# A change to a kernel

A Trainium2 kernel in raw Bass. Each change is traced through the code before it is run; then its result is given, and at the end why.

## The inputs

From the reference program:

~~~python
D_MODEL = 1024
BATCH = 1
SEQ = 128
DEPTH = 2
DEC_BATCH = 1
DEC_SEQ = 256
PAST_LEN = 128
GRID_W = 64
CHUNK = 128
QBLOCK = 128
WINDOW = 128
ROPE_THETA = 10000.0
EPS = 1e-6
NEG_INF = -1e30
A_WIDTH = 512
A_GROUPS = 4
A_GDIM = A_WIDTH // A_GROUPS
B_HEADS = 8
B_KV_HEADS = 2
B_GROUP = B_HEADS // B_KV_HEADS
B_HEAD_DIM = 64
B_WIDTH = B_HEADS * B_HEAD_DIM
B_SCALE = B_HEAD_DIM ** -0.5
EVEN_IN = 2 * A_WIDTH + B_WIDTH + 2 * B_KV_HEADS * B_HEAD_DIM
EVEN_SPLIT = (A_WIDTH, 2 * A_WIDTH, 2 * A_WIDTH + B_WIDTH, 2 * A_WIDTH + B_WIDTH + B_KV_HEADS * B_HEAD_DIM)
C_HEADS = 16
C_Q_LORA = 384
C_KV_LORA = 256
C_NOPE = 64
C_ROPE = 32
C_QK = C_NOPE + C_ROPE
C_V = 64
C_SCALE = C_QK ** -0.5
ODD_IN = C_Q_LORA + C_KV_LORA + C_ROPE
N_GROUPS = 4
EXPERTS_PER_GROUP = 8
N_EXPERTS = N_GROUPS * EXPERTS_PER_GROUP
TOP_K = 2
D_EXPERT = 256
kernel_name = "hybrid_diffusion_prefix_trunk_step"
f32 = jnp.float32
~~~

The reference program's inputs, by name, type and shape:

~~~text
x_prompt: float32 [1, 128, 1024]
x_sample: float32 [1, 256, 1024]
cache_l0_k: float32 [1, 128, 2, 64]
cache_l0_v: float32 [1, 128, 2, 64]
cache_l1_ckv: float32 [1, 128, 256]
cache_l1_kpe: float32 [1, 128, 32]
c: float32 [1, 1024]
c_ctx: float32 [1024]
l0_g_norm1: float32 [1024]
l0_g_norm2: float32 [1024]
l0_w_ada: float32 [1024, 6144]
l0_b_ada: float32 [6144]
l0_w_in: float32 [1024, 1792]
l0_g_vnorm: float32 [512]
l0_w_s: float32 [4, 128, 128]
l0_b_s: float32 [4, 128]
l0_g_q: float32 [64]
l0_g_k: float32 [64]
l0_sink: float32 [8]
l0_w_o: float32 [1024, 1024]
l0_w_rg: float32 [1024, 4]
l0_b_rg: float32 [4]
l0_w_re: float32 [1024, 32]
l0_b_re: float32 [32]
l0_w1: float32 [32, 1024, 256]
l0_w3: float32 [32, 1024, 256]
l0_w2: float32 [32, 256, 1024]
l1_g_norm1: float32 [1024]
l1_g_norm2: float32 [1024]
l1_w_ada: float32 [1024, 6144]
l1_b_ada: float32 [6144]
l1_w_in: float32 [1024, 672]
l1_g_qa: float32 [384]
l1_w_uq: float32 [384, 1536]
l1_g_kva: float32 [256]
l1_w_ukv: float32 [256, 2048]
l1_g_q: float32 [96]
l1_g_k: float32 [96]
l1_w_o: float32 [1024, 1024]
l1_w_rg: float32 [1024, 4]
l1_b_rg: float32 [4]
l1_w_re: float32 [1024, 32]
l1_b_re: float32 [32]
l1_w1: float32 [32, 1024, 256]
l1_w3: float32 [32, 1024, 256]
l1_w2: float32 [32, 256, 1024]
~~~

## The kernel

This version passes the check below. Parts that the changes do not touch are left out, as marked.

~~~python
import math
from contextlib import ExitStack
import numpy as np
import concourse.bass as bass
from concourse import mybir
P = 128
D = 1024
KD = D // P
NT = 3
N_LAYERS = 2
EPS = 1e-6
NEG = -1e30
# ... lines 13 to 28 left out
NE = NG * EPG
# ... lines 30 to 45 left out
HEAD = 20
EARLY = (4, 5)
OVER_GROUP = HEAD - len(EARLY)
# ... lines 49 to 51 left out
LOOPED = HEAD // 4 - 1
def group(e):
    return e if e < EARLY[0] else e - 2 if e < HEAD else e - 1
# ... lines 55 to 61 left out
PAIRS = NE // 2
# ... lines 63 to 80 left out
    both = np.stack([x["c_ctx"].reshape(P, KD), x["c"].reshape(P, KD)], 1).reshape(P, 2 * KD)
# ... lines 82 to 126 left out
SEMS = """cond_in x_in con_in late_in rows_in ov_turns_sp ov_turns_pool v_out cache_in ring_full0 ring_full1 ring_full2 ring_full3 ring_full4 ring_full5
# ... lines 128 to 135 left out
 route_ready rows_ready h2_out idx_in_psum idx_ready xg_in0 xg_in1 gathered xT_ready silu_ready hh_ready hhT_in_psum
# ... lines 137 to 139 left out
def trunk(nc, A, O, Y, M, H, X):
# ... lines 141 to 143 left out
    with ctx:
        S = {name: ctx.enter_context(nc.semaphore(name)) for name in SEMS}
# ... lines 146 to 173 left out
        toki = sb("slot_tokens", PAIRS, dt=i32)
        ov_rows = sb("overflow_rows", 2, dt=i32)
        ps = ctx.enter_context(nc.psum_tensor("psum", [P, 8, 512], f32))
# ... lines 177 to 240 left out
        def pair(t, k):
# ... lines 242 to 299 left out
        def _(sp):
# ... lines 301 to 343 left out
            def block_of(e):
                return e // 2 + e % 2 * PAIRS
            def load_experts(l):
# ... lines 347 to 380 left out
                with sp.Fori(2, HEAD // 4 - 1) as i:
                    for u in range(4):
                        for n in range(3):
                            sp.wait_ge(S["up_done" if n < 2 else "down_done"], i * 4 + (l * NE + u - 1))
                            load_expert(l, i * 2 + ((u + 2) // 2 + u % 2 * PAIRS), u, n).then_inc(arrives(u, n), 16)
                for e in range(HEAD - 2, HEAD):
# ... lines 387 to 392 left out
                for e in range(HEAD, NE):
# ... lines 394 to 396 left out
            def overflow(l):
                sp.wait_ge(S["route_ready"], l + 1)
                count = sp.value_load(ovi[0:1, l, 15:16], min_val=0, max_val=OVER)
                sp.wait_ge(S["up_done"], l * NE + HEAD - 3)
                sp.wait_ge(S["down_done"], l * NE + HEAD - 3)
# ... lines 402 to 421 left out
            def load_pairs(l):
                for buf in range(2):
                    sp.wait_ge(S[f"y_out{buf}"], 16 * (l + 1) * PAIRS)
                for t in range(NT):
                    for k in range(2):
                        sp.dma_start(pair(t, k), Y[(k * NT + t) * P:(k * NT + t + 1) * P, :]).then_inc(S[f"pair_rows{t}"], 16)
# ... lines 428 to 477 left out
        def _(pe):
# ... lines 479 to 611 left out
                for t in range(NT):
                    last = nc.tensor.matmul(ps[0:SLOTS, 7, 8:10], rows_over[:, t, :], ov_numbers[:, t, :],
                                            start=t == 0, stop=t == NT - 1)
                return last
            def transpose_overflow():
                for k in range(KD):
                    last = nc.tensor.transpose(ps[:, k // 4, k % 4 * P:(k % 4 + 1) * P], xg_over[:, k * P:(k + 1) * P], ident)
                return last
            def up(par, mine, w1, w3):
                for k in range(KD):
                    for n, w in enumerate((w1, w3)):
                        last = nc.tensor.matmul(ps[64 * n:64 * n + 64, 2 + par, 0:DE], mine[:, k, :],
                                                part(w, k * DE, DE), start=k == 0, stop=k == KD - 1)
                return last
            def transpose_hh():
                for k in range(2):
                    last = nc.tensor.transpose(ps[:, 4, k * P:(k + 1) * P], hh[:, k * P:(k + 1) * P], ident)
                return last
            def down(par, w2):
                for k in range(2):
                    for n in range(2):
                        last = nc.tensor.matmul(ps[64 * n:64 * n + 64, 5 + par, :], hhT[:, par, k, :],
                                                part(w2, k * D + n * 512, 512),
                                                start=k == 0, stop=k == 1)
                return last
            def experts(l):
                base = l * NE
                def slot(g, n):
                    return (S_MOE[l] + 3 * g + n) % RING
                def matrix(g, n):
                    return early[g[0]][n] if isinstance(g, tuple) else ring[:, slot(g, n), :]
                def filled(g, n, i):
                    if isinstance(g, tuple):
                        if g[0] == EARLY[0]:
                            pe.wait_ge(S["early_in"], 48 * (l + 1))
                        else:
                            pe.wait_ge(S["early2_in"], 64 * (l + 1))
                    else:
                        pe.wait_ge(ring_full[slot(g, n)], i * 16 + 16 * ((U_MOE[l] + 3 * g + n) // RING + 1))
                def step(e, u, g, i, pair=None, ahead=True):
                    par = u % 2
                    pe.wait_ge(S["xT_ready"], e + (base + 2 - par))
                    for n in range(2):
                        filled(g, n, i)
                    up(par, xT[:, u // 2, :, par * SLOTS:(par + 1) * SLOTS], matrix(g, 0), matrix(g, 1)).then_inc(S["up_done"], 1)
                    if not ahead:
                        return
                    if par == 0:
                        pe.wait_ge(S["rows_ready"], pair + (l * PAIRS + 3))
                        slot_tokens(u // 2)
                    else:
                        buf = (u + 1) // 2 % 2
                        pe.wait_ge(S[f"xg_in{buf}"], pair * 8 + 16 * l * (7 + buf) + (16 if u == 1 else 8))
                        transpose_rows(buf)
                def down_step(e, u, g, i):
                    pe.wait_ge(S["hhT_ready"], e + (base + 1))
                    filled(g, 2, i)
                    pe.wait_ge(S["y_evac"], e + (base + 1))
                    down(u % 2, matrix(g, 2)).then_inc(S["down_done"], 1)
                def rest(e):
                    pe.wait_ge(S["hh_ready"], e + (base + 1))
                    transpose_hh().then_inc(S["hhT_in_psum"], 1)
                def place(e):
                    return e % 4, (e,) if e in EARLY else group(e) % 4, group(e) // 4
                pe.wait_ge(S["rows_ready"], l * PAIRS + 1)
                gather(0)
                pe.wait_ge(S["rows_ready"], l * PAIRS + 2)
                slot_tokens(0)
                slot_tokens(1)
                gather(1)
                step(0, *place(0), pair=0)
                rest(0)
                for e in range(1, EARLY[1] + 2):
                    step(e, *place(e), pair=e // 2)
                    down_step(e - 1, *place(e - 1))
                    rest(e)
                with pe.Fori(1, LOOPED) as i:
                    for u in range(4):
                        e = i * 4 + (u + 3)
                        step(e, (u + 3) % 4, (u + 1) % 4, i + (u + 1) // 4, pair=i * 2 + (u + 3) // 2)
# ... lines 692 to 701 stand in the diff
                overflow(l)
                for e in range(HEAD, NE):
                    step(e, *place(e), pair=e // 2, ahead=e + (4 if e % 2 == 0 else 1) < NE)
                    if e > HEAD:
                        down_step(e - 1, *place(e - 1))
                    rest(e)
                down_step(NE - 1, *place(NE - 1))
            def over_matrix(l, n):
                return ring[:, (S_MOE[l] + 3 * (OVER_GROUP % 4) + n) % RING, :]
            def overflow(l):
# ... lines 712 to 717 stand in the diff
                        overflow_tokens().then_inc(S[f"ov_pe_steps{l}"], 1)
                    pe.wait_ge(S[f"ov_x{l}"], b * 16 + 16)
                    transpose_overflow().then_inc(S[f"ov_pe_steps{l}"], 1)
                    pe.wait_ge(S[f"ov_dve_steps{l}"], b * 4 + 3)
                    pe.wait_ge(S[f"ov_w{l}"], b * 48 + 48)
                    up(0, xT_over, over_matrix(l, 0), over_matrix(l, 1)).then_inc(S[f"ov_pe_steps{l}"], 1)
                    pe.wait_ge(S[f"ov_dve_steps{l}"], b * 4 + 4)
                    transpose_hh().then_inc(S[f"ov_pe_steps{l}"], 1)
                    pe.wait_ge(S[f"ov_act_steps{l}"], b * 3 + 2)
                    down(0, over_matrix(l, 2)).then_inc(S[f"ov_pe_steps{l}"], 1)
                with pe.If(count > 0):
                    one(0)
                pe.end_ifs()
                with pe.If(count > 1):
                    with pe.Fori(1, OVER) as b:
                        with pe.If(b < count):
                            one(b)
                        pe.end_ifs()
                pe.end_ifs()
            def router(l):
                def logits(t):
                    wait_hT(2 * l + 1, t + 1)
                    for k in range(KD):
                        last = nc.tensor.matmul(ps[:, LOGITS_BANK[l], t * 36:(t + 1) * 36], h2T[:, t % 2, k, :],
                                                wr[:, l, k, :], start=k == 0, stop=k == KD - 1)
                    last.then_inc(S["logits_in_psum"], 1)
                logits(0)
                logits(1)
                transpose_h(2 * l + 1, hp, 2)
                logits(2)
                if l == 0:
                    transpose_modulation(1, 5)
                pe.wait_ge(S["picks_ready"], l + 1)
                nc.tensor.matmul(ps[:, 7, 0:4 * NE], con[:, C_TRI:C_TRI + P], picks, start=True, stop=False)
                for s in range(NT):
                    last = nc.tensor.matmul(ps[:, 7, (s + 1) * NE:4 * NE], ones[:, :], picks[:, 0:(NT - s) * NE],
                                            start=False, stop=s == NT - 1)
                last.then_inc(S["rank_in_psum"], 1)
            for n in range(KD // 2):
                ada_unit(0, n)
            pe.wait_ge(S["con_in"], 16)
            for t in range(NT):
                transpose_h(0, h3, t)
            for n in range(KD // 2, KD):
                ada_unit(0, n)
            transpose_modulation(0, 7)
            def modulated(k):
                pe.wait_ge(S["mod_dve"], k // 2 + 1)
                if k % 2:
                    pe.wait_ge(S["mod_act"], k // 2 + 1)
            def mix(t):
                if t == 0:
                    pe.wait_ge(S["kc_ready"], 1)
                pe.wait_ge(S["v_ready"], t + 1)
                if t:
                    pe.wait_ge(S["a_ready"], t)
                for g in range(A_GROUPS):
                    last = nc.tensor.matmul(ps[:, 6, g * P:(g + 1) * P], wsT[:, g, :],
                                            va[:, t, g * P:(g + 1) * P], start=True, stop=True)
                last.then_inc(S["mixed_in_psum"], 1)
            def project0(first, width, columns, signal):
                for k in range(KD):
                    if first == U_WIN_QK and k in (3, 5, 7):
                        mix(k // 2 - 1)
                    unit = first + k // 2
                    arrived(unit)
                    if first == U_WIN_UV:
                        modulated(k)
                    for t in range(NT):
                        for n, (c0, c1) in enumerate(columns):
                            at = k % 2 * width
                            last = nc.tensor.matmul(ps[:, 2 * t + n, 0:c1 - c0], hT[:, t, k, :],
                                                    ring[:, unit % RING, at + c0:at + c1],
                                                    start=k == 0, stop=k == KD - 1)
                    if k % 2:
                        last.then_inc(S["units_used"], 1)
            project0(U_WIN_UV, UV, ((0, 512), (512, 1024)), None)
            pe.wait_ge(S["late_in"], LATE * 16)
            for g in range(A_GROUPS):
                last = nc.tensor.transpose(ps[:, 6, g * P:(g + 1) * P], ws[:, g, :], ident)
# ... lines 798 to 1029 left out
        def _(act):
# ... lines 1031 to 1109 left out
            def experts(l):
# ... lines 1111 to 1131 left out
                with act.Fori(1, LOOPED) as i:
# ... lines 1133 to 1137 left out
                for e in range(4 * LOOPED + 1, NE):
                    gate(e, e)
                    if e != HEAD:
                        take_out(e - 1, (e - 1) % 4, (e - 1) // 4)
                    evac_hh(e, e)
                    if e == HEAD - 1:
# ... lines 1144 to 1167 left out
            def scale_pair(l, t):
                act.wait_ge(S[f"pair_rows{t}"], 32 * (l + 1))
                nc.scalar.activation(pair(t, 0), pair(t, 0), ACT.Identity, scale=gates[:, t, 0:1]).then_inc(S["pair_scaled"], 1)
# ... lines 1171 to 1362 left out
        def _(dve):
# ... lines 1364 to 1497 left out
            def one_hot_block(b, done):
                block = slice(b, b + 1) if isinstance(b, int) else bass.ds(b, 1)
                column = slice(NE + b, NE + b + 1) if isinstance(b, int) else bass.ds(b + NE, 1)
                V.tensor_copy(ov_numbers[:, :, 1:2], ov_row_numbers[:, :, block])
                return V.tensor_tensor(rows_over, over(slot_number, 1, [P, NT, SLOTS]),
                                       slotm[:, :, column].to_broadcast([P, NT, SLOTS]), ALU.is_equal)\
                    .then_inc(done, 1)
            def one_hot(j, buf):
# ... lines 1506 to 1508 left out
                for h in range(2):
                    column = j + h * PAIRS
# ... lines 1511 to 1577 left out
                link(V.tensor_copy(scan[0][:, 16:], nover))
                for n in range(5):
                    src = scan[n % 2]
                    link(V.tensor_tensor(scan[(n + 1) % 2][:, 16:], src[:, 16:], src[:, 16 - 2 ** n:16 + NE - 2 ** n], ALU.add))
                link(V.tensor_tensor(ofs, scan[1][:, 16:], nover, ALU.subtract))
            def route_tokens(l):
                link(V.scalar_tensor_tensor(out=first_row, in0=ofs, scalar=-1.0, in1=pri, op0=ALU.add, op1=ALU.add))
                link(V.tensor_tensor(blk, blk, over(first_row, 1, [P, NT, NE]), ALU.mult))
                link(V.tensor_tensor(blk, blk, jumps, ALU.add))
                link(V.tensor_tensor(blk, blk, over(iota[:, 0:NE], 1, [P, NT, NE]), ALU.add))
                for k in range(2):
                    V.tensor_tensor(key, pick2[k], blk, ALU.mult)
                    link(V.tensor_tensor(le, pick2[k], mod, ALU.mult))
                    V.tensor_reduce(blks[:, k, :], key, AX, ALU.add)
                    link(V.tensor_reduce(mods[:, k, :], le, AX, ALU.add))
                link(V.tensor_scalar(mods, mods, 1.0, None, ALU.add))
            def route_overflow(l):
                for k in range(2):
                    dst = slotm[:, :, NE:] if k == 0 else hit
                    link(V.tensor_tensor(dst, over(iota[:, NE:NB], 1, [P, NT, OVER + 1]),
                                         over(blks[:, k, :], 2, [P, NT, OVER + 1]), ALU.is_equal))
                    if k:
                        link(V.scalar_tensor_tensor(out=ov_row_numbers, in0=hit, scalar=float(RESULT_ROWS),
                                                    in1=over(con[:, C_ROW:C_ROW + NT], 2, [P, NT, OVER + 1]),
                                                    op0=ALU.mult, op1=ALU.add))
                    link(V.tensor_tensor(dst, dst, over(mods[:, k, :], 2, [P, NT, OVER + 1]), ALU.mult))
                link(V.tensor_tensor(slotm[:, :, NE:], slotm[:, :, NE:], hit, ALU.add))
                o1, n1 = ofs[0:1, :], scan[1][0:1, 16:]
                bi = over(iota[0:1, 0:OVER], 2, [1, OVER, NE])
                V.tensor_tensor(obs[0:1], over(o1, 1, [1, OVER, NE]), bi, ALU.is_le)
                link(V.tensor_tensor(obs2[0:1], over(n1, 1, [1, OVER, NE]), bi, ALU.is_gt))
                link(V.tensor_tensor(obs[0:1], obs[0:1], obs2[0:1], ALU.mult))
                link(V.tensor_tensor(obs[0:1], obs[0:1], over(iota[0:1, 0:NE], 1, [1, OVER, NE]), ALU.mult))
                link(V.tensor_reduce(obe[0:1], obs[0:1], AX, ALU.add))
                link(V.tensor_copy(ovi[0:1, l, 0:OVER], obe[0:1]))
                V.tensor_copy(ovi[0:1, l, 15:16], n1[:, NE - 1:NE]).then_inc(S["route_ready"], 1)
            def route_gates(l):
                dve.wait_ge(S["gexp_out"], l + 1)
                link(V.tensor_reduce(pg, gexp, AX, ALU.add))
                dve.wait_ge(S["eexp_out"], l + 1)
                V.reciprocal(pg, pg)
                link(V.tensor_scalar(wk[:, :, 0], e21, 1.0, None, ALU.add))
                link(V.reciprocal(wk[:, :, 0], wk[:, :, 0]))
                link(V.tensor_tensor(wk[:, :, 1], e21, wk[:, :, 0], ALU.mult))
                link(V.tensor_tensor(gates[:, :, :], wk, over(pg, 2, [P, NT, 2]), ALU.mult))
            def experts(l):
                base = l * NE
                def take_rows(half, buf, count):
                    dve.wait_ge(S["gathered"], count)
                    part = slice(half * (KD // 2), (half + 1) * (KD // 2))
                    V.tensor_copy(xT[:, buf, part, :], ps[:, half, :].rearrange("p (k s) -> p k s", s=P))\
                        .then_inc(S["xT_ready"], 1)
                def take_tokens(j, buf):
                    dve.wait_ge(S["idx_in_psum"], l * PAIRS + 2 if isinstance(j, int) and j < 2 else j + (l * PAIRS + 1))
                    for h in range(2):
                        block = j + h * PAIRS
                        block = slice(block, block + 1) if isinstance(j, int) else bass.ds(block, 1)
                        found = ps[h * SLOTS:(h + 1) * SLOTS, 7, 4 * buf + h:4 * buf + h + 1]
                        for n in range(2):
                            V.tensor_scalar(rowi[n * SLOTS:(n + 1) * SLOTS, block], found, float(NOWHERE + n), None, ALU.add)
                    column = slice(j, j + 1) if isinstance(j, int) else bass.ds(j, 1)
                    V.tensor_scalar(toki[:, column], ps[:, 7, 4 * buf + 2:4 * buf + 3], float(NOWHERE), None, ALU.add)\
                        .then_inc(S["idx_ready"], 1)
                def product(e, u):
                    dve.wait_ge(S["silu_ready"], e + (base + 1))
                    V.tensor_tensor(hh[64:128, :], silu, ps[64:128, 2 + u % 2, 0:DE], ALU.mult)\
                        .then_inc(S["hh_ready"], 1)
                def ahead(e, j, u):
                    if u % 2 == 0:
                        take_tokens(j + 2, u // 2)
                        one_hot(j + 3, (u // 2 + 1) % 2)
                    else:
                        for half in range(2):
                            take_rows(half, (u // 2 + 1) % 2, e + (base + 2 + half))
                link(V.memset(hh[0:64, :], 0.0))
                take_rows(0, 0, base + 1)
                take_tokens(0, 0)
                take_tokens(1, 1)
                take_rows(1, 0, base + 2)
                one_hot(2, 0)
# ... lines 1658 to 1670 stand in the diff
                    for u in range(4):
                        product(i * 4 + u, u)
                        ahead(i * 4 + u, i * 2 + u // 2, u)
                for e in range(4 * LOOPED, NE):
                    if e == HEAD:
                        overflow(l)
                    product(e, e % 4)
                    j = e // 2
                    if e % 2 == 0:
                        if j + 2 < PAIRS:
                            take_tokens(j + 2, j % 2)
                        if j + 3 < PAIRS:
                            one_hot(j + 3, (j + 1) % 2)
# ... lines 1684 to 1693 stand in the diff
                    V.tensor_scalar(ov_rows[n * SLOTS:(n + 1) * SLOTS, 1:2], ps[0:SLOTS, 7, 9:10], float(NOWHERE + n), None, ALU.add)
                V.tensor_scalar(ov_rows[0:SLOTS, 0:1], ps[0:SLOTS, 7, 8:9], float(NOWHERE), None, ALU.add)\
                    .then_inc(S[f"ov_dve_steps{l}"], 1)
            def overflow(l):
                dve.wait_ge(S["route_ready"], l + 1)
                count = dve.value_load(ovi[0:1, l, 15:16], min_val=0, max_val=OVER)
                dve.wait_ge(S["xT_ready"], l * NE + HEAD + 2)
                def one(b):
                    if not isinstance(b, int):
                        one_hot_block(b, S[f"ov_dve_steps{l}"])
                        overflow_rows(l, b)
                    dve.wait_ge(S[f"ov_pe_steps{l}"], b * 5 + 2)
                    for half in range(2):
                        last = V.tensor_copy(xT_over[:, half * 4:half * 4 + 4, :],
                                             ps[:, half, :].rearrange("p (k s) -> p k s", s=P)[:, :, 0:SLOTS])
                    last.then_inc(S[f"ov_dve_steps{l}"], 1)
                    dve.wait_ge(S[f"ov_act_steps{l}"], b * 3 + 1)
                    V.tensor_tensor(hh[64:128, :], silu, ps[64:128, 2, 0:DE], ALU.mult).then_inc(S[f"ov_dve_steps{l}"], 1)
                    dve.wait_ge(S[f"ov_pe_steps{l}"], b * 5 + 5)
                    dve.sem_inc(S[f"ov_free{l}"], 1)
                with dve.If(count > 0):
                    one(0)
                dve.end_ifs()
                with dve.If(count > 1):
                    with dve.Fori(1, OVER) as b:
                        with dve.If(b < count):
                            dve.wait_ge(S[f"ov_out{l}"], b * 16)
                            one(b)
                        dve.end_ifs()
                dve.end_ifs()
                dve.sem_inc(S["ov_passed"], 1)
            def combine(l, t):
                dve.wait_ge(S[f"pair_rows{t}"], 32 * (l + 1))
                p0, p1 = pair(t, 0), pair(t, 1)
                dve.wait_ge(S["pair_scaled"], 3 * l + t + 1)
                link(V.scalar_tensor_tensor(out=p0, in0=p1, scalar=gates[:, t, 1:2], in1=p0,
                                            op0=ALU.mult, op1=ALU.add))
                dve.wait_ge(S["g2_in"], 32 * (l + 1))
                link(V.tensor_tensor(p0, p0, G[:, cond_of(t), :], ALU.mult))
                dve.wait_ge(S["x_back"], 48 * (l + 1))
                V.tensor_tensor(x[:, t, :], x[:, t, :], p0, ALU.add).then_inc(S["x_updated"], 1)
                dve.wait_ge(S["x_updated"], 6 * l + 4 + t)
            V.memset(scT[:, :, :], 0.0)
            V.memset(eps[:, :], EPS)
            V.memset(ones[:, :], 1.0).then_inc(S["tiles_cleared"], 1)
            def mixed():
                for t in range(NT):
                    dve.wait_ge(S["mixed_in_psum"], t + 1)
                    for g in range(A_GROUPS):
                        part = slice(g * P, (g + 1) * P)
                        last = V.scalar_tensor_tensor(out=cat0[:, t, part], in0=ps[:, 6, part],
                                                      scalar=bsT[:, g:g + 1], in1=ua[:, t, part],
                                                      op0=ALU.add, op1=ALU.mult)
                    last.then_inc(S["a_ready"], 1)
            for t in range(NT):
                norm(0, t)
            for t in range(NT):
                evac_h(0, hT, t)
            dve.wait_ge(S["hT_act"], NT)
            modulation(0, 0)
            modulation_columns(0, 7)
            dve.wait_ge(S["mod_ready"], 1)
            for k in range(0, KD, 2):
                V.tensor_scalar(hT[:, 0, k, :], hT[:, 0, k, :], scale(0, 0, k), shift(0, 0, k), ALU.mult, ALU.add)
                V.tensor_scalar(hT[:, 1:3, k, :], hT[:, 1:3, k, :], scale(0, 1, k), shift(0, 1, k), ALU.mult, ALU.add)\
                    .then_inc(S["mod_dve"], 1)
            dve.wait_ge(S["late_in"], LATE * 16)
            for t in range(NT):
                dve.wait_ge(S["v_in"], t + 1)
                link(V.bn_stats(ss[:, 40:46], va[:, t, :]))
                link(V.bn_aggr(ss[:, 46 + 2 * t:48 + 2 * t], ss[:, 40:46]))
            V.tensor_copy(ss[:, 32:35], ss[:, 47:53:2]).then_inc(S["var_ready"], 1)
            dve.wait_ge(S["var_roots"], 1)
            link(V.reciprocal(ss[:, 60:63], ss[:, 36:39]))
            for t in range(NT):
                v = va[:, t, :]
                link(V.tensor_scalar(v, v, ss[:, 46 + 2 * t:47 + 2 * t], ss[:, 60 + t:61 + t],
                                     ALU.subtract, ALU.mult))
                V.tensor_tensor(v, v, gvn[:, :], ALU.mult).then_inc(S["v_ready"], 1)
            modulation(0, 1)
# ... lines 1774 to 2027 left out
        def _(pool):
# ... lines 2029 to 2036 left out
            def fetch_tokens(l, j):
                buf = j % 2
                pool.wait_ge(S["idx_ready"], l * PAIRS + j + 1)
# ... lines 2040 to 2044 left out
            def put_rows(l, e):
                block = e // 2 + e % 2 * PAIRS
# ... lines 2047 to 2050 left out
            def fetch_overflow(l, b):
                pool.wait_ge(S[f"ov_dve_steps{l}"], b * 4 + 2)
# ... lines 2053 to 2077 left out
            for l in range(N_LAYERS):
# ... lines 2079 to 2101 left out
                for e in range(NE):
                    if e % 2 == 0 and e // 2 + 2 < PAIRS:
                        fetch_tokens(l, e // 2 + 2)
                    if e == HEAD - 2:
                        fetch_overflow(l, 0)
                    put_rows(l, e)
                    if e == HEAD - 1:
# ... lines 2109 to 2139 left out
~~~

## The check

Each version is built for the chip and then run in the instruction-level simulator with its race detector on. The run must end, and the outputs must be finite and agree with the reference within bounds. A version can fail by a data race, a semaphore race, a deadlock, NaN or inf, wrong values, a read of memory that it has not written, or a refusal by the build. The simulator fills memory that was never written with NaN and refuses most reads of bytes that still belong to an earlier tile. The race detector takes semaphore waits and drains, with what follows from them, as order. Queue order serves between TensorE's matmuls and transposes, except in the row-tile case below; on another engine it does not order a compute instruction's write after an earlier compute instruction's read, whatever the distance. It also counts as data races, when nothing orders them, two engines on one PSUM bank and 32-partition quadrant, reads included; two matmuls from different row tiles of one tiling mode into one bank and quadrant; and two Pool instructions in which different Q7 cores both read or both write the same 16 partitions, the cores being counted from each operand's start partition. A wait on an engine's compute instruction covers its earlier compute instructions. Most reads of SBUF or PSUM bytes last written under another tensor's name are refused, padding included.

## Change 1, to the kernel above

~~~diff
--- before.py
+++ after.py
@@ -692,10 +692,11 @@
                         down_step(i * 4 + (u + 2), (u + 2) % 4, u, i)
                         rest(e)
                 for e in range(4 * LOOPED + 3, HEAD):
-                    step(e, *place(e), pair=e // 2)
                     if e == HEAD - 1:
+                        pe.wait_ge(S["idx_ready"], l * PAIRS + HEAD // 2 + 2)
                         pe.wait_ge(S[f"ov_dve_steps{l}"], 1)
                         overflow_tokens().then_inc(S[f"ov_pe_steps{l}"], 1)
+                    step(e, *place(e), pair=e // 2)
                     down_step(e - 1, *place(e - 1))
                     rest(e)
                 down_step(HEAD - 1, *place(HEAD - 1))
@@ -712,6 +713,7 @@
                 pe.wait_ge(S["route_ready"], l + 1)
                 count = pe.value_load(ovi[0:1, l, 15:16], min_val=0, max_val=OVER)
                 pe.wait_ge(S[f"ov_dve_steps{l}"], 2)
+                pe.wait_ge(S["xT_ready"], l * NE + HEAD + 2)
                 def one(b):
                     if not isinstance(b, int):
                         pe.wait_ge(S[f"ov_dve_steps{l}"], b * 4 + 1)
@@ -1658,13 +1660,10 @@
                 route_blocks(l)
                 product(0, 0)
                 ahead(0, 0, 0)
-                route_tokens(l)
                 product(1, 1)
                 ahead(1, 0, 1)
-                route_overflow(l)
                 product(2, 2)
                 ahead(2, 1, 2)
-                route_gates(l)
                 product(3, 3)
                 ahead(3, 1, 3)
                 with dve.Fori(1, LOOPED) as i:
@@ -1684,10 +1683,15 @@
                     elif j + 1 < PAIRS:
                         for half in range(2):
                             take_rows(half, (j + 1) % 2, e + (base + 2 + half))
+                    if e == 4 * LOOPED:
+                        route_tokens(l)
+                    if e == HEAD - 3:
+                        route_overflow(l)
+                        one_hot_block(0, S[f"ov_dve_steps{l}"])
                     if e == HEAD - 2:
-                        one_hot_block(0, S[f"ov_dve_steps{l}"])
-                    if e == HEAD - 1:
                         overflow_rows(l, 0)
+                    if e == HEAD:
+                        route_gates(l)
             def overflow_rows(l, b):
                 dve.wait_ge(S[f"ov_pe_steps{l}"], b * 5 + 1)
                 for n in range(2):
~~~

### Trace

1. Hunks, in order.
 - PE, e = 19: a new wait on `idx_ready` and `overflow_tokens()` (bank 7, columns 8:10) go before `step(19)`.
 - PE `overflow`: a new wait on `xT_ready`.
 - DVE, experts 0 to 2: `route_tokens`, `route_overflow` and `route_gates` leave.
 - DVE tail: `route_tokens` goes to e = 16, `route_overflow` and `one_hot_block(0)` to 17, `overflow_rows` to 18 (was 19), `route_gates` to 20.

2. Constants: HEAD = 20, LOOPED = 4, PAIRS = 16, NE = 32. The DVE tail `range(4 * LOOPED, NE)` starts at 16, so every new index is reached once. The PE loop `e = i * 4 + (u + 3)` ends at 18, and the tail loop is e = 19 only.

3. Is the `idx_ready` wait reachable? It needs 16l + 12. `take_tokens(0)` and `(1)` give 2, and each even e adds one: e = 0 gives 3, e = 16 gives 11, e = 18 (`take_tokens(11)`) gives 12. That call needs `idx_in_psum` 12, from PE's `step(18)` with pair 9; `rows_ready` 12 for it comes from `one_hot(11)` at DVE e = 16. PE has issued `step(18)` before the wait, so it closes.

4. Can the new rendezvous deadlock? DVE at 18 runs `product(18)`, `take_tokens(11)`, `one_hot(12)`, then `overflow_rows`, waiting for `ov_pe_steps` 1. PE's `rest(18)` needs `hh_ready` 19 from `product(18)`, already past. PE then needs idx 12 and `ov_dve_steps` 1, the latter given at DVE e = 17. Both precede the DVE wait. Pool at 18 waits for `idx_ready` 12 and then steps 2, with `put_rows(17)` already issued. No printed cycle.

5. Bank 7: does `overflow_tokens` write while DVE reads? The last reader is `take_tokens(11)`; its final read carries the `idx_ready` increment, which covers its earlier reads too. Next, `overflow_rows` reads bank 7 after `ov_pe_steps` 1. The next PE write there outside `overflow(l)` is `slot_tokens` in `step(20)`. Its `rows_ready` 13 comes from `one_hot(12)`, before `overflow_rows`, and would not protect the read. However, PE's `overflow(l)` stands between and waits for `ov_dve_steps` 2, the increment on the last `ov_rows` write. Closed. The Trainium skill's page on PSUM says `first_mm` clears bits and leaves data, so `start` at t = 0 harms no older column.

6. Banks 0 and 1: steps 2 used to come after `take_rows` at e = 19 and now comes before. Could `transpose_overflow` overwrite rows still being copied? The new wait asks `xT_ready` 32l + 22. Initial 2, plus 2 for each odd e from 1 to 19, makes 22 exactly. Those last copies need `gathered` 32l + 21 and 22 from `step(19)`'s `transpose_rows`, issued before `overflow`; `product(19)` needs `up(19)`, also before. The count is met and the copies are covered.

7. Other banks in the overflow: `up(0)` writes bank 2, last used by expert 18. `overflow_rows` at 18 follows `product(18)`, whose `silu_ready` wait follows the gate, so the readers are done. Later overflow stages keep their step waits.

8. `route_ready` now rises at DVE e = 17. Who waits? PE's `overflow` follows `step(19)`; DVE's is at e = 20; the ACT code has a branch at HEAD - 1, contents left out. SP's `overflow` itself asks `up_done` 17 beyond it. Does DVE e = 17 need a weight that SP loads after this wait? SP's Fori ends at i = 3, u = 3, expert 17, and `for e in range(HEAD - 2, HEAD)` covers 18 and 19. SP's call site is left out; nothing printed closes a cycle.

9. Data of the moved routing: `route_overflow` reads `blks`, `mods`, `ofs` and `scan[1]`, each ended by a `link`. `one_hot_block(0)` reads `ov_row_numbers` and `slotm[:, :, NE:]`, both linked earlier. Expert `one_hot` columns are j + h * PAIRS, below NE, disjoint from the late slotm write. Whether a routing scratch shares bytes with something written in between lies in omitted allocation lines; no printed write touches one.

10. `gates` at e = 20: ACT's `scale_pair` reads after `pair_rows`, loaded once `y_out` counts all pairs, which depends on `product(21)` and later `hh_ready` increments. DVE issues these after the linked gates write, so the read is ordered. `gexp_out` was awaited by expert 3 before, so a later wait cannot stall.

11. Pool's gather may start earlier, but its indices wait for steps 2, and PE waits for `ov_x`. Its destination's allocation and any aliasing are left out.

12. Forecast: pass. The riskiest access is `transpose_overflow` into banks 0 and 1, closed by the `xT_ready` wait at 22; bank 7 is closed by `idx_ready` 12. The residual risk is unseen aliasing of routing scratch.

Verdict before the run: it passes the check (chance of passing: 80 in 100).

### Result

The version passed the check. It also gave the right result on a Trainium2 chip.

## Why change 1 passed

A near version failed with a data race:

~~~text
PsumBankConflict: PSUM bank conflict (core 0): PE WRITE(psum) and the earlier DVE READ(psum) both use PSUM bank 0, partitions 0-31, and nothing orders them: the earlier instruction is DVE instruction #431 and engine PE is only synchronized with DVE instructions through #430.
Prior Instruction I-6601 : DVE TensorCopy wait:S[gathered]>=21 out=[dt.float32@scratch_set+6656:[[10240, 128], [1, 512]]] in=[dt.float32@psum_set:[[4096, 128], [1, 512]]]  update:S[xT_ready]++1
[cut]
~~~

From that version to this one:

~~~diff
--- before.py
+++ after.py
@@ -714,4 +714,5 @@
                 count = pe.value_load(ovi[0:1, l, 15:16], min_val=0, max_val=OVER)
                 pe.wait_ge(S[f"ov_dve_steps{l}"], 2)
+                pe.wait_ge(S["xT_ready"], l * NE + HEAD + 2)
                 def one(b):
                     if not isinstance(b, int):
~~~

The place where it could most easily have broken is PSUM banks 0 and 1. `transpose_overflow` writes them on PE, while DVE's `take_rows` for expert 19 copies out of them.

In the earlier passing kernel `overflow_rows(l, 0)` ran at `e == HEAD - 1`, after those copies. PE's wait for `ov_dve_steps` 2 therefore covered them. The change runs it at `HEAD - 2`, so value 2 comes before the copies. The added `pe.wait_ge(S["xT_ready"], l * NE + HEAD + 2)` restores the order: 2 initial copies plus 2 for each of the ten odd experts 1 to 19 make 22.

The near version lacks only that line. Its message names bank 0 and a DVE TensorCopy waiting for `gathered` 21, which is half 0 at expert 19 in layer 0 (19 + 2). PE's order with DVE stops one instruction earlier, at #430, likely `product(19)`, which PE meets through `rest(19)`. The PE write is not identified; it is likely `transpose_overflow`.

The rule is in the check and in the message: two engines on one bank and quadrant need order. The Trainium skill's PSUM page calls such an overlap a hardware error on the chip.

The trace in hindsight. Step 6 decided it: it asked whether `transpose_overflow` could overwrite rows still being copied, and counted `xT_ready` to exactly 22. The near version's message confirms that hazard. Step 5's closing of bank 7 also holds: `idx_ready` 12 covers the last reads by `take_tokens(11)`, and `ov_dve_steps` 2 covers the reads in `overflow_rows`.

Steps 8, 9 and 11 rested partly on left-out lines: SP's call site, the routing scratch's allocation, and the gather's destination. The pass settles those doubts for the simulator's run, and the chip gave the right result.

To carry over. When a signalling instruction moves earlier on its engine, list the earlier-issued accesses its semaphore used to cover. Where nothing else orders a PSUM read that now comes after it, have the other engine wait for a count that covers that read before it writes that bank.
